# A change to a kernel

A Trainium2 kernel in raw Bass. Each change is traced through the code before it is run; then its result is given, and at the end why.

## The inputs

From the reference program:

~~~python
D_MODEL = 1024
BATCH = 1
SEQ = 512
DEPTH = 2
HEAD_DIM = 64
N_HEADS_A = D_MODEL // (2 * HEAD_DIM)
N_HEADS_B = D_MODEL // (2 * HEAD_DIM)
N_HEADS_C = D_MODEL // (2 * HEAD_DIM)
A_WIDTH = N_HEADS_A * HEAD_DIM
B_WIDTH = N_HEADS_B * HEAD_DIM
HYB_IN = 3 * A_WIDTH + 3 * B_WIDTH + N_HEADS_B
DIFF_QK = 2 * N_HEADS_C * HEAD_DIM
DIFF_V = N_HEADS_C * 2 * HEAD_DIM
D_FF = 2816
CONV_WIDTH = 3
ROPE_THETA = 10000.0
DILATED_PATTERNS = ((128, 1), (512, 4), (2048, 16))
BLOCK_Q = 128
NORM_EPS = 1e-6
SUBLN_EPS = 1e-5
N_EVEN = (DEPTH + 1) // 2
N_ODD = DEPTH // 2
D_MIX = D_MODEL
W_CONV = D_MIX // 4
W_GLA = D_MIX // 4
W_MLA = D_MIX // 4
W_CFM = D_MIX // 4
SC_WIDTH = 3
GLA_HEADS = 4
GLA_DV = W_GLA // GLA_HEADS
GLA_DK = GLA_DV // 2
GLA_LOWRANK = 16
GLA_TAU = 16.0
GLA_CHUNK = 64
MLA_HEADS = 4
MLA_V_DIM = W_MLA // MLA_HEADS
MLA_NOPE = 64
MLA_ROPE = 32
MLA_Q_RANK = 256
MLA_KV_RANK = 128
ROPE_BASE = 10000.0
Q_BLOCK = 128
CFM_WIDTH = 31
FFN_CONV_WIDTH = 3
def setup_inputs(seed=0):
    out = dict(first_inputs(seed))
    for name, value in second_inputs(seed + 1).items():
        if name != "x":
            out[name + "_2"] = value
    return out
def setup_inputs(seed=0):
    import zlib
    import numpy as np
    out = dict(_drawn_inputs(seed))
    spreads = {}
    factors = {'diff_subln': 3.844,
     'ffn_conv_b': 6.098,
     'b_gla_a_2': 8.0,
     'g_gla_head_2': 8.0,
     'g_mla_q_2': 8.0,
     'g_mla_kv_2': 7.305,
     'g_cfm_ln_2': 8.0,
     'b_cfm_ln_2': 8.0,
     'g_branch_2': 5.26}
    for name, (base, spread) in spreads.items():
        noise = np.random.default_rng([zlib.crc32(name.encode()), seed]).standard_normal(out[name].shape)
        drawn = base * np.exp(spread * noise) if base else spread * noise
        out[name] = __import__('jax').numpy.asarray(drawn.astype(out[name].dtype))
    for name, factor in factors.items():
        out[name] = (out[name] * factor).astype(out[name].dtype)
    return out
~~~

## The kernel

This version passes the check below. Parts that the changes do not touch are left out, as marked.

~~~python
import math
from contextlib import ExitStack
import concourse.bass as bass
from concourse import mybir
import numpy as np
F32 = mybir.dt.float32
F32R = mybir.dt.float32r
I32 = mybir.dt.int32
U8 = mybir.dt.uint8
ALU = mybir.AluOpType
ACT = mybir.ActivationFunctionType
P = 128
T = 512
NB = T // P
D = 1024
KD = D // P
FF = 2816
FC = FF // P
HC = FC // 2
DH = 64
# ... lines 21 to 24 left out
NEG, BIG = -1e30, 3e38
W8, W11 = KD * P, HC * P
ROW = 4 * T
ARENA = 21056
PAD = 2
CFM_W = 31
CPAD = CFM_W // 2
GLA_DK, GLA_TAU, RANK = 32, 16.0, 16
GLA_LEVELS = 7
MLA_NOPE, MLA_ROPE = 64, 32
# ... lines 35 to 37 left out
KH = KD // 2
GROUPS = [("hyb_in", B1_IN, W8), ("out0a", KD, KH * P), ("out0b", KD, KH * P), *ffn_groups(0),
          ("diff_in", DIFF_IN, W8), ("out1a", KD, KH * P), ("out1b", KD, KH * P), *ffn_groups(1),
          ("mix_in0", MIX_IN, W8), ("out2a", KD, KH * P), ("out2b", KD, KH * P), *ffn_groups(2),
          ("mix_in1", MIX_IN, W8), ("out3a", KD, KH * P), ("out3b", KD, KH * P), *ffn_groups(3)]
FIRST = {name: sum(t for _, t, _ in GROUPS[:n]) for n, (name, _, _) in enumerate(GROUPS)}
WIDTH = [w for _, t, w in GROUPS for _ in range(t)]
TILES = len(WIDTH)
(M_GA, M_GATE, M_A, M_GK, M_GQ, M_GV, M_CKV, M_CQ, M_KR, M_SC, M_SH, M_SB, M_GG) = (
    0, 1, 3, 5, 6, 7, 9, 10, 12, 13, 15, 17, 19)
# ... lines 48 to 57 left out
        for name, at in SUMS_BEFORE.items():
# ... lines 59 to 68 left out
class Index:
    def __init__(self, n, i=None):
        self.n, self.i, self.slot = n, i, n % 2
    def at(self, k):
        return self.n + k if self.i is None else self.n + k + 2 * self.i
    def turn(self, k=0, by=1):
        v = by * (self.n // 2 + k)
        return v if self.i is None else v + by * self.i
    def after(self, k):
        return Index(self.n + k, self.i)
def pairs(eng, n, count):
    with eng.Fori(0, count // 2) as i:
        yield i, Index(n, i), Index(n + 1, i)
def wait(eng, sem, value):
    if not isinstance(value, int) or value > 0:
        eng.wait_ge(sem, value)
class Link:
    def __init__(self, eng, sem):
        self.eng, self.sem, self.n, self.i, self.per = eng, sem, 0, None, 0
# ... lines 88 to 105 left out
        self.at, self.n = {}, 0
    def add(self, name, columns):
        self.at[name] = self.n
# ... lines 109 to 129 left out
def allocate(nc, ctx):
    b = Buffers()
    def sb(name, shape, dtype=F32):
        return ctx.enter_context(nc.sbuf_tensor(name, shape, dtype))
    b.vec = sb("vec", [P, VEC.n])
    b.glmask = sb("glmask", [P, GLA_LEVELS, P], U8)
    b.aup = sb("aup", [P, P])
# ... lines 137 to 144 left out
    b.raw = sb("raw", [P, 2, W11])
    b.whi = sb("whi", [P, 2, W11], F32R)
    b.wlo = sb("wlo", [P, 2, W11], F32R)
# ... lines 148 to 159 left out
    b.mean = sb("mean", [P, T])
# ... lines 161 to 169 left out
    def at(region, name, shape, dtype=F32, offset=0):
        n = int(np.prod(shape[1:]))
        limit = size if region == arena_at else 2 * KD * T
        assert offset + n <= limit, (name, offset + n, limit)
        return nc.alloc_sbuf_tensor_at(name, shape, dtype, offset=region + 4 * offset), (offset + n + 7) // 8 * 8
    b.n_hi, n = at(low_at, "n_hi", [P, KD, T], F32R)
    b.n_lo, _ = at(low_at, "n_lo", [P, KD, T], F32R, n)
# ... lines 177 to 182 left out
    b.gate, n = at(arena_at, "gate", [P, T + 2 * PAD], F32, n)
    b.up, n = at(arena_at, "up", [P, T + 2 * PAD], F32, n)
    b.heads, _ = at(arena_at, "heads", [P, 16, T], F32R)
    b.qk, n = at(arena_at, "qk", [P, 16, T])
    b.v, n = at(arena_at, "v", [P, NB, D], F32, n)
# ... lines 188 to 191 left out
    b.mx, mx = at(arena_at, "mx", [P, MIX_IN, T])
# ... lines 193 to 200 left out
    b.G, b.X, b.S, b.O = (ctx.enter_context(nc.psum_tensor(f"bank_{x}", [P, 2, T], F32)) for x in "GXSO")
    def sem(name):
        return ctx.enter_context(nc.semaphore(name))
    b.gains_in = sem("gains_in")
    b.square_in = sem("square_in")
    b.tables_in = sem("tables_in")
    b.vec_in = sem("vec_in")
    b.rare_in = sem("rare_in")
    b.x_in = [sem(f"x_in{n}") for n in range(X_LOADS)]
# ... lines 210 to 215 stand in the diff
    b.evacuated = sem("evacuated")
    b.dve_order = sem("dve_order")
    b.act_order = sem("act_order")
    b.acc_ready = sem("acc_ready")
    b.last_ready = sem("last_ready")
# ... lines 221 to 228 left out
    b.gained = sem("gained")
    b.shifted = sem("shifted")
    b.shift_squared = sem("shift_squared")
    b.shift_summed = sem("shift_summed")
# ... lines 233 to 239 stand in the diff
    b.normed = sem("normed")
    b.nhi_ready = sem("nhi_ready")
    b.nlo_ready = sem("nlo_ready")
    b.resid_squared = sem("resid_squared")
# ... lines 244 to 249 left out
    b.posted = sem("posted")
# ... lines 251 to 296 left out
    b.loaded = [sem(f"loaded{k}") for k in range(2)]
# ... lines 298 to 307 left out
    return FIRST[name], next(t for n, t, _ in GROUPS if n == name)
def load_tile(sp, b, g, weights, m, width):
    wait(sp, b.lo_ready, g.at(-1))
    sp.dma_start(b.raw[:, g.slot, 0:width], weights[m]).then_inc(b.loaded[g.slot], 16)
X_LOADS = 4
EARLY_TILES = 8
GAINS = VEC.at["conv_w0"]
SQUARE = CONST.at["ident"]
def load_start(sp, b, weights, x, const, vec, lam, glmask, pos):
# ... lines 317 to 320 left out
    for n in range(X_LOADS):
        rows = slice(n * per, (n + 1) * per)
        sp.dma_start(b.h[:, rows, :], x[rows].rearrange("k p t -> p k t")).then_inc(b.x_in[n], 16)
# ... lines 324 to 339 left out
def load_group(sp, b, name, weights):
    g0, tiles = group_tiles(name)
    width, done = WIDTH[g0], 0
    if g0 == 0:
        done = EARLY_TILES
    for i, g, g_next in pairs(sp, g0 + done, tiles - done):
        load_tile(sp, b, g, weights, 2 * i + done, width)
        load_tile(sp, b, g_next, weights, 2 * i + done + 1, width)
    if (tiles - done) % 2:
        load_tile(sp, b, Index(g0 + tiles - 1), weights, tiles - 1, width)
def split_lo(pool, b, g, width):
    pool.wait_ge(b.hi_ready, g.at(1))
    wait(pool, b.gemm_done, g.at(-1))
    pool.tensor_tensor(b.wlo[:, g.slot, 0:width], b.raw[:, g.slot, 0:width], b.whi[:, g.slot, 0:width],
                       ALU.subtract).then_inc(b.lo_ready, 1)
def split_lo_dve(dve, b, g):
    width = WIDTH[g.n]
    dve.wait_ge(b.hi_ready, g.n + 1)
    dve.tensor_tensor(b.wlo[:, g.slot, 0:width], b.raw[:, g.slot, 0:width], b.whi[:, g.slot, 0:width],
                      ALU.subtract).then_inc(b.lo_ready, 1)
def split_lo_group(pool, b, name):
    g0, tiles = group_tiles(name)
    if name.startswith("out1"):
        return
    if name == "up1a":
        pool.wait_ge(b.lo_ready, g0)
    width, done = WIDTH[g0], 0
    if g0 == 0:
        pool.wait_ge(b.lo_ready, 2)
# ... lines 369 to 379 stand in the diff
            return
        width = WIDTH[g.n]
# ... lines 382 to 397 stand in the diff
    for k in part or range(pieces):
        if ready is not None:
            ready(k)
        w = slice(k * P, (k + 1) * P)
# ... lines 402 to 407 stand in the diff
    gemm(pe, b, g, b.n_hi, b.n_lo, KD)
def first_gemms_n(pe, b, g0, nlo, q=None):
    def ready(k):
        if q is not None and k == KH:
            norm_sum(pe, b, q)
# ... lines 413 to 418 stand in the diff
        pe.matmul(b.S[:, 0, :], b.k["ones"], b.acc[:, :], start=True, stop=True).then_inc(b.sum_done, 1)
    else:
        pe.matmul(b.S[:, 0, :], b.k["ones"], b.acc[:, :], start=True, stop=False)
        pe.wait_ge(b.last_ready, q)
        pe.matmul(b.S[:, 0, :], b.k["ones"], b.sq[:, 0, :], start=False, stop=True).then_inc(b.sum_done, 1)
def rms_scale_act(act, b, link, q):
    exp_and_ln(act)
    act.wait_ge(b.sum_done, q + 1)
    link(act.activation(b.rstd[:, :], b.S[:, 0, :], ACT.Ln, bias=b.eps1, scale=1.0 / D))
    act.activation(b.rstd[:, :], b.rstd[:, :], ACT.Exp, scale=-0.5).then_inc(b.rstd_ready, 1)
def exp_and_ln(act):
    act.preload_act_table_set("natural_log_exp_and_others")
def gained_hi_act(act, b, gain, k):
    act.activation(b.n_hi[:, k, :], b.h[:, k, :], ACT.Copy, scale=v_(b, gain, k)).then_inc(b.nhi_ready, 1)
def gained_lo_dve(dve, b, gain, nhi, k):
    dve.wait_ge(b.nhi_ready, nhi + k + 1)
    dve.scalar_tensor_tensor(b.n_lo[:, k, :], b.h[:, k, :], v_(b, gain, k), b.n_hi[:, k, :], ALU.mult,
                             ALU.subtract).then_inc(b.nlo_ready, 1)
WIDE_ADDS = ("d3", "q1", "q2", "q3", "d4", "q4", "d5", "d6", "q5", "q6")
NARROW_ADDS = ("d3", "q1", "q3", "d5", "q5")
class Norm:
# ... lines 440 to 445 stand in the diff
        self.shifts |= {5: (5,), 6: (6,), 7: (7,)}
    def added(self, name):
        return self.before + self.names.index(name) + 1
NORMS = [Norm(0, "down1b", "ln_in_g", "ln_in_b", 48), Norm(1, "out2b", "ln1_g0", "ln1_b0", 64),
# ... lines 450 to 455 left out
def norm_tile_pe(pe, b, x, m):
    def first(src, start=False):
        return pe.matmul(b.O[:, 0, :], b.k["ones"], src, start=start, stop=False)
# ... lines 459 to 491 left out
    pe.matmul(b.O[:, 0, :], b.k["ones"], b.h[:, 7, :], start=False, stop=True).then_inc(b.first_moment, 1)
    pe.wait_ge(b.shift_squared, 8 * x.n + 8)
    pe.matmul(b.S[:, 1, :], b.k["ones"], square_at(b, x, 7), start=False, stop=True).then_inc(b.second_moment, 1)
def norm_products_pe(pe, b, x, hi, lo, pieces, ready):
    for m in range(KD):
        gemm(pe, b, Index(x.g0 + m), hi, lo, pieces, ready if m == 0 else None)
        norm_tile_pe(pe, b, x, m)
def norm_tile_act(act, b, x, m):
    split_hi(act, b, Index(x.g0 + m + 2))
    if x.plain:
        act.wait_ge(b.evacuated, x.g0 + m + 1)
# ... lines 503 to 505 left out
        act.activation(b.h[:, m, :], b.h[:, m, :], ACT.Copy, scale=v_(b, "final_norm", m)).then_inc(b.gained, 1)
    if m == 2:
        act.wait_ge(b.part_summed, x.n + 1)
        act.activation(b.mean[:, :], b.S[:, 0, :], ACT.Copy, scale=1.0 / (2 * P)).then_inc(b.shift_ready, 1)
# ... lines 510 to 513 left out
        if k >= 5:
            free = {5: "q1", 6: "q1", 7: "q3"} if x.narrow else {5: "q1", 6: "q2", 7: "q3"}
            act.wait_ge(b.shift_summed, x.added(free[k]))
        act.activation(square_at(b, x, k), b.h[:, k, :], ACT.Square).then_inc(b.shift_squared, 1)
def norm_end_act(act, b, x):
# ... lines 519 to 525 stand in the diff
    act.activation(b.rstd[:, :], b.rstd[:, :], ACT.Exp, scale=-0.5).then_inc(b.scale_ready, 1)
    def biased(k):
        if x.split:
# ... lines 529 to 534 stand in the diff
            if k >= 2:
                biased(k - 2)
        else:
            biased(k)
    if x.split:
        biased(KD - 2)
        biased(KD - 1)
def norm_tile_dve(dve, b, x, m):
    n, h = x.n, [b.h[:, k, :] for k in range(KD)]
    def add(dst, one, two, name, before=None, shifted=0, squared=0):
# ... lines 545 to 550 left out
        assert x.names.index(name) >= 0
        dve.tensor_tensor(dst, one, two, ALU.add).then_inc(b.shift_summed, 1)
    residual_dve(dve, b, Index(x.g0 + m), m)
    if m == 1:
        if x.plain:
            dve.wait_ge(b.gained, 2)
        dve.wait_ge(b.evacuated, x.g0 + 2)
        dve.tensor_tensor(b.acc[:, :], h[0], h[1], ALU.add).then_inc(b.part_ready, 1)
    if x.plain and 1 <= m < KD - 1:
        dve.wait_ge(b.plain_squared, m + 1)
        wait(dve, b.plain_summed, m - 1)
# ... lines 562 to 564 left out
    for k in x.shifts.get(m, ()):
        if x.plain:
            dve.wait_ge(b.gained, k + 1)
        dve.wait_ge(b.evacuated, x.g0 + k + 1)
        dve.tensor_tensor(h[k], h[k], b.mean[:, :], ALU.subtract).then_inc(b.shifted, 1)
# ... lines 570 to 584 left out
    if not x.narrow and m == 5:
        add(acc, acc, h[4], "d4", "d3", shifted=5)
        add(total, total, square_at(b, x, 4), "q4", "q3", squared=5)
    if not x.narrow and m == 6:
        add(acc, acc, h[5], "d5", "d4", shifted=6)
# ... lines 590 to 607 stand in the diff
    if x.plain:
        variance.then_inc(b.plain_summed, 1)
# ... lines 610 to 624 stand in the diff
        low(KD - 1)
def products_pe(pe, b, name, hi, lo, pieces, ready):
    g0, tiles = group_tiles(name)
    gemm(pe, b, Index(g0), hi, lo, pieces, ready)
    gemm(pe, b, Index(g0 + 1), hi, lo, pieces)
    for i, g, g_next in pairs(pe, g0 + 2, tiles - 2):
        gemm(pe, b, g, hi, lo, pieces)
        gemm(pe, b, g_next, hi, lo, pieces)
def products_act(act, b, name, gain=None):
    g0, tiles = group_tiles(name)
    width = WIDTH[g0]
    if gain:
        for k in range(tiles):
            split_hi(act, b, Index(g0 + k + 2))
            if k:
                act.wait_ge(b.evacuated, g0 + k)
                gained_hi_act(act, b, gain, k - 1)
        act.wait_ge(b.evacuated, g0 + tiles)
        gained_hi_act(act, b, gain, tiles - 1)
        return
    for i, g, g_next in pairs(act, g0, tiles - 2):
        split_hi(act, b, g.after(2), width)
# ... lines 647 to 649 left out
def products_dve(dve, b, name, alpha):
    g0, tiles = group_tiles(name)
    for i, g, g_next in pairs(dve, g0, tiles):
        for s, x in enumerate((g, g_next)):
            h = b.h[:, bass.ds(2 * i + s, 1), :].rearrange("p a t -> p (a t)")
            dve.wait_ge(b.gemm_done, x.at(1))
            dve.scalar_tensor_tensor(h, h, float(alpha), b.G[:, x.slot, :], ALU.mult, ALU.add).then_inc(b.evacuated, 1)
def squared_products_dve(dve, b, link, name, gain, nhi):
    g0, tiles = group_tiles(name)
    link(dve.memset(b.acc[:, :], 0.0))
    for k in range(tiles):
# ... lines 661 to 664 left out
        dve.wait_ge(b.evacuated, g0 + k + 1)
        link(dve.tensor_tensor(b.sq[:, 0, :], h, h, ALU.mult))
        if k == tiles - 1:
            dve.sem_inc(b.last_ready, 1)
        else:
            link(dve.tensor_tensor(b.acc[:, :], b.acc[:, :], b.sq[:, 0, :], ALU.add))
        if k:
            gained_lo_dve(dve, b, gain, nhi, k - 1)
# ... lines 673 to 686 stand in the diff
            act.wait_ge(b.conv_done, c + 1)
            act.activation(b.silu[:, :], b.conv[:, :], ACT.Silu).then_inc(b.silu_done, 1)
            act.wait_ge(b.prod_done, c + 1)
# ... lines 690 to 705 stand in the diff
def ffn_up_dve(dve, b, link, name, c0, first, taps_at, bias, gate_w, up_w):
    g0, tiles = group_tiles(name)
    def convolve(dst, src, w, c, bias):
        s = taps_at
        if bias:
            link(dve.tensor_scalar(dst[:, :], src[:, s:s + T], v_(b, w, c), v_(b, bias, c), ALU.mult, ALU.add))
        else:
            link(dve.tensor_scalar(dst[:, :], src[:, s:s + T], v_(b, w, c), None, ALU.mult))
        link(dve.scalar_tensor_tensor(dst[:, :], src[:, s + 1:s + 1 + T], v_(b, w, FC + c), dst[:, :], ALU.mult, ALU.add))
        return dve.scalar_tensor_tensor(dst[:, :], src[:, s + 2:s + 2 + T], v_(b, w, 2 * FC + c), dst[:, :], ALU.mult,
                                        ALU.add)
    passes = HC
    with dve.Fori(0, passes) as i:
        link.loop(i, 2 if not up_w else 5)
        g, c = Index(g0, i), first + i
        if not up_w:
            take_scaled(dve, b, g, b.gate[:, PAD:PAD + T])
        dve.wait_ge(b.evacuated, g.at(1))
        convolve(b.conv, b.gate, gate_w, c, bias).then_inc(b.conv_done, 1)
        if not up_w:
            take_scaled(dve, b, Index(g0 + 1, i), b.up[:, PAD:PAD + T])
        dve.wait_ge(b.evacuated, g.at(2))
        up = b.up[:, PAD:PAD + T]
        if up_w:
            link(convolve(b.conv_up, b.up, up_w, c, None))
            up = b.conv_up[:, :]
        dve.wait_ge(b.silu_done, c0 + i + 1)
        dve.tensor_tensor(b.prod[:, :], b.silu[:, :], up, ALU.mult).then_inc(b.prod_done, 1)
        dve.wait_ge(b.act_hi, c0 + i + 1)
        dve.tensor_tensor(b.a_lo[:, bass.ds(i, 1), :].rearrange("p a t -> p (a t)"), b.prod[:, :],
                          b.a_hi[:, bass.ds(i, 1), :].rearrange("p a t -> p (a t)"), ALU.subtract).then_inc(b.act_lo, 1)
    link.end(passes)
def ffn_pe(pe, b, f, nlo, q=None, norm=None):
    for half, tag in enumerate("ab"):
        ffn_up_pe(pe, b, f"up{f}{tag}", nlo, None if half else q)
        c0 = FC * f + HC * half
        ready = lambda k: pe.wait_ge(b.act_lo, c0 + k + 1)
# ... lines 743 to 747 left out
    for half, tag in enumerate("ab"):
# ... lines 749 to 760 left out
    for half, tag in enumerate("ab"):
# ... lines 762 to 772 left out
def transpose_pe(pe, b, g, p, src):
    pe.wait_ge(b.evacuated, g.at(1))
    wait(pe, b.x_free[p.slot], p.turn())
    for j in range(NB):
        mm = pe.transpose(b.X[:, p.slot, j * P:(j + 1) * P], src[:, j * P:(j + 1) * P], b.k["ident"])
# ... lines 778 to 782 left out
def keep_v_dve(dve, b, p, v, f):
    dve.wait_ge(b.posted, p.at(1))
    dst = v[:, :, bass.ds(f * P, P)]
# ... lines 786 to 826 left out
    link(act.activation(forget(b, 3), forget(b, 2), ACT.Exp, scale=-1.0))
# ... lines 828 to 837 left out
def input_gemm_pe(pe, b, a, n, part=None):
# ... lines 839 to 875 left out
    for n, part in a.parts.get(step, ()):
# ... lines 877 to 891 left out
    tiles = [(x, o) for o in range(2) for x in "qk"]
# ... lines 893 to 900 left out
    a.tiles, a.lead, a.roped = tiles, lead, roped
    a.parts, a.ends, a.follows = {}, {}, {0: [lead - 1]}
    for at, (n, k) in enumerate((n, k) for n in range(lead, len(tiles)) for k in range(KD)):
# ... lines 904 to 923 left out
class Attention:
# ... lines 925 to 942 left out
    def scores(self, b, h, i, branch):
        rows = slice(0, MLA_NOPE + MLA_ROPE)
# ... lines 945 to 955 left out
    def rows(self, h):
# ... lines 957 to 963 left out
def attention_pe(pe, b, a, taken, also=lambda step: None):
    for step in range(a.steps):
        u, w, t = step, step - a.lag - 1, step - a.lag
        if u < a.units:
            h, i = a.unit(u)
            for branch in range(a.branches):
                wait(pe, b.masked, max(a.read(u - 3 + a.branches, branch), a.masked0))
                products = a.scores(b, h, i, branch)
                for n, (q, k) in enumerate(products):
                    mm = pe.matmul(a.bank(b, u, branch)[:, 0:a.keys(i)], q, k, start=(n == 0), stop=(n == len(products) - 1))
            mm.then_inc(b.scored, 1)
        if 0 <= w < a.units and w % a.group == a.group - 1:
# ... lines 976 to 979 left out
            for j in range(NB):
                first = j * P if a.causal else 0
                for h in heads:
                    mm = pe.matmul(b.O[a.rows(h), (a.out0 + out) % 2, first:T], a.values(b, h, j), a.pt(b, h)[:, j, first:T],
# ... lines 984 to 986 left out
        if 0 <= t < a.units:
# ... lines 988 to 991 left out
            for j in range(a.keys(i) // P):
                mm = pe.transpose(b.X[:, p.slot, j * P:(j + 1) * P], a.probs(b, t)[:, j * P:(j + 1) * P], b.k["ident"])
# ... lines 994 to 1054 left out
        self.n, self.at, self.nlo = n, at, (8, 32)[n]
# ... lines 1056 to 1060 left out
class HybridPairs:
    def __init__(self, post):
        self.n, self.pairs, self.lag, self.buffers, self.group = 0, 8, LAG[0], 3, NB
        self.units = self.pairs * NB
        self.steps = self.units + self.lag + 3
        self.g0 = FIRST["hyb_in"]
# ... lines 1067 to 1083 left out
    def rows(self, x):
# ... lines 1085 to 1098 left out
        self.g0 = FIRST["diff_in"]
# ... lines 1100 to 1127 left out
def hyb_scores_pe(pe, b, a, u):
# ... lines 1129 to 1132 left out
    for x in range(2):
        q, k = b.qk[a.rows(x), a.tile(o), i * P:(i + 1) * P], b.qk[a.rows(x), a.tile(o) + 4, 0:a.keys(i)]
        mm = pe.matmul(b.S[:, x, 0:a.keys(i)], q, k, start=True, stop=True)
    mm.then_inc(b.scored, 1)
def hyb_values_pe(pe, b, a, o):
# ... lines 1138 to 1142 left out
    for j in range(NB):
        for x in range(2):
            h = 2 * o + x
            mm = pe.matmul(b.O[a.rows(x), o % 2, j * P:T], b.v[:, j, h * DH:(h + 1) * DH], b.pt[:, x, j, j * P:T],
# ... lines 1147 to 1149 left out
def hyb_transposes_pe(pe, b, a, t):
    o, i = a.unit(t)
    for x in range(2):
# ... lines 1153 to 1155 left out
        for j in range(i + 1):
            mm = pe.transpose(b.X[:, p.slot, j * P:(j + 1) * P], b.probs[:, a.small(t, x), j * P:(j + 1) * P], b.k["ident"])
# ... lines 1158 to 1192 left out
    for i, g, g_next in pairs(pe, x.b + 2, KD - 2):
# ... lines 1194 to 1238 left out
def hyb_attention_dve(dve, b, link):
    a, outa = ATT_HYB, FIRST["out0a"]
    for step in range(a.steps):
# ... lines 1242 to 1248 left out
        for x in range(2):
            if u < a.units:
# ... lines 1251 to 1258 left out
                dve.tensor_tensor_reduce(out=b.probs[:, n, 0:keys], in0=b.S[:, x, 0:keys], in1=a.mask(b, o, i, x)[:, 0:keys],
                                         scale=-1.0, scalar=BIG, op0=ALU.add, op1=ALU.min,
# ... lines 1261 to 1321 left out
def diff_scores_pe(pe, b, a, u):
# ... lines 1323 to 1327 left out
    for x in range(2):
        rows = slice(DH * x, DH * x + DH)
        mm = pe.matmul(b.S[:, x, 0:a.keys(i)], b.qk[rows, h, i * P:(i + 1) * P], b.qk[rows, KD + h, 0:a.keys(i)],
                       start=True, stop=True)
    mm.then_inc(b.scored, 1)
def diff_values_pe(pe, b, a, h):
# ... lines 1334 to 1336 left out
    for j in range(NB):
        mm = pe.matmul(b.O[:, h % 2, j * P:T], b.v[:, j, h * P:(h + 1) * P], b.pt[:, h % 2, j, j * P:T], start=(j == 0),
                       stop=(j == NB - 1), skip_group_check=True)
    mm.then_inc(b.headed, 1)
def diff_transposes_pe(pe, b, a, t):
# ... lines 1342 to 1345 left out
    for j in range(i + 1):
        mm = pe.transpose(b.X[:, p.slot, j * P:(j + 1) * P], b.probs[:, a.small(t, 0), j * P:(j + 1) * P], b.k["ident"])
# ... lines 1348 to 1483 left out
    for part in TWO_PI:
# ... lines 1485 to 1495 left out
FAR = (GLA_LEVELS, GLA_LEVELS + 1)
LEVELS = (*FAR, *range(GLA_LEVELS))
# ... lines 1498 to 1500 left out
        for part in range(2 if level == FAR[1] else 1):
# ... lines 1502 to 1504 left out
SCAN = scan_uses()
SCAN_ACT = sum(u[3] == "act" for u in SCAN)
SCAN_DVE = len(SCAN) - SCAN_ACT
# ... lines 1508 to 1514 left out
def scan_scores_pe(pe, b, l, which):
# ... lines 1516 to 1522 left out
    for first in range(uses[0], uses[-1] + 1, 4):
        part = SCAN[first][2]
        for n in range(first, first + 4):
            if n >= 4:
                who = SCAN[n - 4][3]
                done = l * (SCAN_ACT if who == "act" else SCAN_DVE) + scan_count(n - 3, who)
                pe.wait_ge(b.g_copy_act if who == "act" else b.g_copy_dve, done)
        for j in range(2 if which == FAR[1] else NB):
            for n in range(first, first + 4):
                h = SCAN[n][1]
                out, rows = scan_bank(b, n), slice(GLA_DK * h, GLA_DK * (h + 1))
                if which == FAR[1]:
                    s, t, width = 2 * part + j, 2 * P * (1 - part), 2 * P
                else:
                    s, t, width = j, (j ^ 1 if which == FAR[0] else j) * P, P
                mm = pe.matmul(out[:, j * width:(j + 1) * width], k[rows, s * P:(s + 1) * P], q[rows, t:t + width],
# ... lines 1539 to 1541 left out
def scan_copy_act(act, b, l, which):
    for n in scan_range(which):
        level, h, part, who = SCAN[n]
        act.wait_ge(b.g_score, l * len(SCAN) + n + 1)
        at = h * NB * T
        bank = scan_bank(b, n)
        if level == "same":
            act.activation(b.scores_t[:, at:at + NB * (T + P)].rearrange("p (j w) -> p j w", w=T + P)[:, :, 0:P],
                           bank.rearrange("p (j c) -> p j c", j=NB), ACT.Copy).then_inc(b.g_copy_act, 1)
# ... lines 1551 to 1555 left out
        else:
            o = at + 2 * part * T + (1 - part) * 2 * P
            act.activation(strided(b.scores_t, o, T, 2, 2 * P), bank.rearrange("p (j c) -> p j c", j=2),
                           ACT.Copy).then_inc(b.g_copy_act, 1)
# ... lines 1560 to 1564 left out
def scan_decays_dve(dve, b, link, l, turn):
    half = 2 ** LEVELS[turn]
# ... lines 1567 to 1578 left out
def scan_exp_act(act, b, l, turn):
    act.wait_ge(b.g_diff, l * len(LEVELS) + turn + 1)
    x = b.decayed[:, turn % 2, :, :]
    act.activation(x, x, ACT.Exp, scale=1.0 / GLA_TAU).then_inc(b.g_exp, 1)
def gla_pool(pool, b, l):
    for turn in range(len(LEVELS)):
        pool.wait_ge(b.g_exp, l * len(LEVELS) + turn + 1)
        x = b.decayed[:, turn % 2, :, :]
        pool.tensor_tensor(x, x, b.mx[:, M_GK:M_GQ + 1, :], ALU.mult).then_inc(b.g_op, 1)
def scan_mask_dve(dve, b, l, level):
    for n, (lev, h, _, _) in enumerate(SCAN):
# ... lines 1590 to 1592 left out
        at = h * NB * T
        dst = b.scores_t[:, at:at + NB * (T + P)].rearrange("p (j w) -> p j w", w=T + P)[:, :, 0:P]
# ... lines 1595 to 1599 left out
        dve.copy_predicated(dst, mask, scan_bank(b, n).rearrange("p (j c) -> p j c", j=NB)).then_inc(b.g_copy_dve, 1)
def x_at(l, name, n=0):
    return Index(POST_MIX + MIX_POSTS * l + MIX_ORDER.index((name, n)))
def free_bank(pe, b, p):
    wait(pe, b.x_free[p.slot], p.turn())
def taken_out(eng, b, p):
    eng.wait_ge(b.x_free[p.slot], p.turn(1))
def ones_pe(pe, b, p, ones, tiles):
    free_bank(pe, b, p)
    for n, x in enumerate(tiles):
        mm = pe.matmul(b.X[:, p.slot, :], b.k[ones], x, start=(n == 0), stop=(n == len(tiles) - 1))
    mm.then_inc(b.posted, 1)
def mla_k(b, h):
    return b.mla_k3[:, :] if h == 3 else b.mx[:, (M_GA, M_GATE, M_GATE + 1)[h], :]
MLA_SCALE = (MLA_NOPE + MLA_ROPE) ** -0.5
ATT_MLA = [Attention(2 + l, 4, 1, False, 2, [x_at(l, "ATT", u).n for u in range(16)]) for l in range(LAYERS)]
BRANCHES = ((0, M_SB), (1, M_GK), (3, M_A), (2, M_GV))
SCAN_TILE = 7
LATE_TILES = 19
MIX_OUT_STEP = 14
TAPS = (9, 3, 3, 1, 1, 1, 1, 1, 1, 1, 4, 4)
def mixer_pe(pe, b, l):
# ... lines 1622 to 1635 stand in the diff
        if turn == 0:
            pe.wait_ge(b.evacuated, g0 + M_GQ + 1)
            scan_scores_pe(pe, b, l, "same")
        if turn == 3:
            for j in range(2):
                transpose_pe(pe, b, Index(g0 + M_GV + j), x_at(l, "VG", j), b.mx[:, M_GV + j, :])
        if turn == 7:
            pe.wait_ge(b.mla_sq, 3 * (l + 1))
            ones_pe(pe, b, x_at(l, "SUMS"), "ones", [b.sq[:, 0, :]])
            ones_pe(pe, b, x_at(l, "SUMS", 1), "ones", [b.sq[:, 1, :], b.mixed[:, 0, :]])
# ... lines 1646 to 1648 left out
    for m in range(4):
        p = x_at(l, "UKV", m)
        free_bank(pe, b, p)
        pe.matmul(b.X[:, p.slot, :], b.ukv[:, m * P:(m + 1) * P], b.mx[:, M_CKV, :], start=True,
                  stop=True).then_inc(b.posted, 1)
    tile(LATE_TILES - 2)
    for m in range(3):
        p = x_at(l, "UQ", m)
        free_bank(pe, b, p)
        for k in range(2):
            mm = pe.matmul(b.X[:, p.slot, :], b.uq[:, k, m * P:(m + 1) * P], b.mx[:, M_CQ + k, :], start=(k == 0),
                           stop=(k == 1))
        mm.then_inc(b.posted, 1)
# ... lines 1662 to 1669 left out
    for pair in range(2):
        for j in range(NB):
            for h in (2 * pair, 2 * pair + 1):
                rows, at = slice(DH * (h % 2), DH * (h % 2) + DH), (h * NB + j) * T
                mm = pe.matmul(b.O[rows, pair, :], b.mx[:, M_GV + pair, j * P + DH * (h % 2):j * P + DH * (h % 2) + DH],
                               b.scores_t[:, at:at + T], start=(j == 0), stop=(j == NB - 1), skip_group_check=True)
                if j == NB - 1:
                    mm.then_inc(b.g_pv, 1)
# ... lines 1678 to 1680 left out
    def also(step):
# ... lines 1682 to 1690 left out
        for name, at in SUMS_BEFORE.items():
# ... lines 1692 to 1696 left out
            elif name == "VAR":
                pe.wait_ge(b.cfm_sq, 2 * (l + 1))
                ones_pe(pe, b, x_at(l, "VAR"), "ones", [b.mixed[:, 0, :], b.mixed[:, 1, :]])
            elif name == "HEAD":
                for j in range(2):
                    pe.wait_ge(b.head_sq, 2 * l + j + 1)
                    ones_pe(pe, b, x_at(l, "HEAD", j), "ones64", [b.mixed[:, j, :]])
            else:
                branch_sum_pe(pe, b, l, int(name[-1]))
    attention_pe(pe, b, ATT_MLA[l], lambda k: wait(pe, b.out_taken, 2 * l + k if k > 0 else 0), also)
    for part in (range(KH // 2), range(KH // 2, KH)):
        for m in range(2):
            mix_out_pe(pe, b, l, "b", m, part)
    for m in range(2, KD):
        mix_out_pe(pe, b, l, "b", m, range(KH))
        norm_tile_pe(pe, b, NORMS[2 * l + 1], m)
def mix_out_pe(pe, b, l, half, m, part):
    at = KH * (half == "b")
    gemm(pe, b, Index(FIRST[f"out{2 + l}{half}"] + m), b.n_hi, b.n_lo, KH,
         (lambda k: pe.wait_ge(b.nlo_ready, 56 + 24 * l + at + k + 1)) if m == 0 else None, part, at, at)
def branch_sum_pe(pe, b, l, n):
    pe.wait_ge(b.br_sq, 8 * l + 2 * n + 2)
    ones_pe(pe, b, x_at(l, f"BRANCH{n}"), "ones", [b.sq[:, 0, :], b.sq[:, 1, :]])
def mixer_pool(pool, b, l):
# ... lines 1721 to 1727 stand in the diff
                pool.wait_ge(b.evacuated, g0 + M_GQ + 1)
            x = b.decayed[:, turn % 2, :, :]
            pool.tensor_tensor(x, x, b.mx[:, M_GK:M_GQ + 1, :], ALU.mult).then_inc(b.g_op, 1)
def mixer_act(act, b, link, l, mixw):
    g0 = FIRST[f"mix_in{l}"]
    if l:
        act.wait_ge(b.headed, HEADS0[3])
    act.dma_start(b.uq[:, :, :], mixw[l, :, 0:6 * P].rearrange("p (k m) -> p k m", k=2)).then_inc(b.mix_w_in, 16)
    act.dma_start(b.ukv[:, :], mixw[l, :, 6 * P:10 * P]).then_inc(b.mix_w_in, 16)
    act.dma_start(b.aup[:, :], mixw[l, :, 10 * P:11 * P]).then_inc(b.mix_w_in, 16)
    exp_and_ln(act)
# ... lines 1739 to 1745 stand in the diff
    for d in range(2):
        p = x_at(l, "AUP", d)
        act.wait_ge(b.posted, p.at(1))
        act.activation(b.gate_in[:, d, :], b.X[:, p.slot, :], ACT.Identity, bias=v_(b, f"gla_b{l}", d)).then_inc(b.x_free[p.slot], 1)
    x = b.gate_in[:, 2:4, :]
    act.wait_ge(b.gate_abs, l + 1)
    link(act.activation(x, x, ACT.Exp, scale=-1.0))
    act.activation(x, x, ACT.Ln, bias=b.one).then_inc(b.gate_log, 1)
    tile(2)
    act.wait_ge(b.evacuated, g0 + M_GATE + 2)
# ... lines 1756 to 1765 left out
    for turn, level in enumerate(LEVELS):
        tile(SCAN_TILE + turn)
# ... lines 1768 to 1772 left out
        if turn == 6:
            act.wait_ge(b.evacuated, g0 + M_CQ + 2)
            for src, dst in ((M_CKV, b.sq[:, 0, :]), (M_CQ, b.sq[:, 1, :]), (M_CQ + 1, b.mixed[:, 0, :])):
                act.activation(dst, b.mx[:, src, :], ACT.Square).then_inc(b.mla_sq, 1)
        if turn == 7:
            for d, (dst, n) in enumerate(((b.rstd, P), (b.mean, 2 * P))):
                p = x_at(l, "SUMS", d)
                act.wait_ge(b.posted, p.at(1))
                act.activation(dst[:, :], b.X[:, p.slot, :], ACT.Ln, bias=b.eps2, scale=1.0 / n).then_inc(b.x_free[p.slot], 1)
            for d, dst in enumerate((b.rstd, b.mean)):
                taken_out(act, b, x_at(l, "SUMS", d))
                act.activation(dst[:, :], dst[:, :], ACT.Exp, scale=-0.5).then_inc(b.mla_rs, 1)
# ... lines 1785 to 1787 left out
    for m in range(4):
        p = x_at(l, "UKV", m)
        act.wait_ge(b.posted, p.at(1))
        if m < 2:
            act.activation(mla_k(b, 2 * m)[0:MLA_NOPE], b.X[0:MLA_NOPE, p.slot, :], ACT.Copy)
            act.activation(mla_k(b, 2 * m + 1)[0:MLA_NOPE], b.X[MLA_NOPE:, p.slot, :], ACT.Copy).then_inc(b.x_free[p.slot], 1)
        else:
            act.activation(b.mixed[:, m - 2, :], b.X[:, p.slot, :], ACT.Copy).then_inc(b.x_free[p.slot], 1)
    tile(LATE_TILES - 2)
    for m in range(3):
        p = x_at(l, "UQ", m)
        act.wait_ge(b.posted, p.at(1))
        if m < 2:
            act.activation(b.mla_q[0:MLA_NOPE, 2 * m, :], b.X[0:MLA_NOPE, p.slot, :], ACT.Copy, scale=MLA_SCALE)
            act.activation(b.mla_q[0:MLA_NOPE, 2 * m + 1, :], b.X[MLA_NOPE:, p.slot, :], ACT.Copy,
                           scale=MLA_SCALE).then_inc(b.x_free[p.slot], 1)
        else:
            act.activation(b.mx[:, M_CKV, :], b.X[:, p.slot, :], ACT.Copy, scale=MLA_SCALE).then_inc(b.x_free[p.slot], 1)
# ... lines 1806 to 1809 left out
    def also(step):
        if step < 2 * (MIX_IN - LATE_TILES) and step % 2:
            tile(LATE_TILES + step // 2)
        if step == 2:
            for j, dst in enumerate((b.rstd, b.mean)):
                p = x_at(l, "HEAD", j)
                act.wait_ge(b.posted, p.at(1))
# ... lines 1817 to 1868 left out
def branch_squares_act(act, b, l, n):
    number, tile = BRANCHES[n]
    done, count = {0: (b.y_a, l + 1), 1: (b.y_b, 2 * (l + 1)), 3: (b.y_d, 2 * (l + 1)), 2: (b.out_taken, 2 + 2 * l)}[number]
# ... lines 1872 to 1912 left out
def mla_rope_dve(dve, b, link, l):
    high = slice(MLA_NOPE, MLA_NOPE + MLA_ROPE)
    for n, x in enumerate((b.mx[:, M_CKV, :], b.mx[:, M_KR, :])):
# ... lines 1916 to 1920 left out
        for h in range(4):
            rows, dst = (slice(MLA_ROPE * h, MLA_ROPE * (h + 1)), b.mla_q[high, h, :]) if n == 0 else (high, mla_k(b, h)[high])
# ... lines 1923 to 1925 left out
    g0 = FIRST[f"mix_in{l}"]
# ... lines 1927 to 2028 left out
        for n, (scale, low) in enumerate(((8, 10), (10, 12), (16, 18))):
# ... lines 2030 to 2163 left out
    for name, width in (("rot64", DH), ("rot32", MLA_ROPE)):
# ... lines 2165 to 2187 left out
def ffn_arrays(n, up, down):
    gate_up = up.reshape(D, 2, FC, P).transpose(0, 2, 1, 3).reshape(D, 2 * FF)
# ... lines 2190 to 2221 left out
def hybrid_columns(kind, o):
    width = 512
# ... lines 2224 to 2226 left out
def arrays_of(x):
# ... lines 2228 to 2233 left out
    for l in range(LAYERS):
# ... lines 2235 to 2239 left out
        rows = [x["w_out_2"][l][2 * P * n:2 * P * (n + 1)] for n, _ in BRANCHES]
# ... lines 2241 to 2244 left out
        aup = np.zeros((P, P), np.float32)
# ... lines 2246 to 2262 left out
~~~

## The check

Each version is built for the chip and then run in the instruction-level simulator with its race detector on. The run must end, and the outputs must be finite and agree with the reference within bounds. A version can fail by a data race, a semaphore race, a deadlock, NaN or inf, wrong values, a read of memory that it has not written, or a refusal by the build. The simulator fills memory that was never written with NaN and refuses most reads of bytes that still belong to an earlier tile. The race detector takes semaphore waits and drains, with what follows from them, as order. Queue order serves between TensorE's matmuls and transposes, except in the row-tile case below; on another engine it does not order a compute instruction's write after an earlier compute instruction's read, whatever the distance. It also counts as data races, when nothing orders them, two engines on one PSUM bank and 32-partition quadrant, reads included; two matmuls from different row tiles of one tiling mode into one bank and quadrant; and two Pool instructions in which different Q7 cores both read or both write the same 16 partitions, the cores being counted from each operand's start partition. A wait on an engine's compute instruction covers its earlier compute instructions. Most reads of SBUF or PSUM bytes last written under another tensor's name are refused, padding included.

## Change 1, to the kernel above

~~~diff
--- before.py
+++ after.py
@@ -210,6 +210,9 @@
     b.x_squared = sem("x_squared")
     b.mix_w_in = sem("mix_w_in")
     b.stored = sem("stored")
+    b.half_free = sem("half_free")
+    b.half_hi = sem("half_hi")
+    b.half_lo = sem("half_lo")
     b.hi_ready = sem("hi_ready")
     b.lo_ready = sem("lo_ready")
     b.gemm_done = sem("gemm_done")
@@ -233,7 +236,6 @@
     b.first_moment = sem("first_moment")
     b.second_moment = sem("second_moment")
     b.moment_squared = sem("moment_squared")
-    b.moment_ready = sem("moment_ready")
     b.variance_ready = sem("variance_ready")
     b.scale_ready = sem("scale_ready")
     b.centred = sem("centred")
@@ -369,11 +371,35 @@
         done = 2
     if name == "diff_in":
         tiles = DVE_SPLITS - g0
+    if name in RAMPS:
+        done = 4
+        for m in range(2):
+            split_lo(pool, b, Index(g0 + m), width)
+        for m in range(2):
+            ramp_lo(pool, b, name, m)
     for i, g, g_next in pairs(pool, g0 + done, tiles - done):
         split_lo(pool, b, g, width)
         split_lo(pool, b, g_next, width)
     if (tiles - done) % 2:
         split_lo(pool, b, Index(g0 + tiles - 1), width)
+RAMPS = ("mix_in0", "up2a", "mix_in1", "up3a")
+HALF = W8 // 2
+def ramp_lo(pool, b, name, m):
+    g = Index(FIRST[name] + 2 + m)
+    pool.wait_ge(b.half_hi, 2 * RAMPS.index(name) + m + 1)
+    pool.tensor_tensor(b.wlo[:, g.slot, 0:HALF], b.raw[:, g.slot, 0:HALF], b.whi[:, g.slot, 0:HALF],
+                       ALU.subtract).then_inc(b.half_lo, 1)
+    pool.wait_ge(b.hi_ready, g.n + 1)
+    pool.tensor_tensor(b.wlo[:, g.slot, HALF:W8], b.raw[:, g.slot, HALF:W8], b.whi[:, g.slot, HALF:W8],
+                       ALU.subtract).then_inc(b.lo_ready, 1)
+def ramp_first_hi(act, b, name, m):
+    g = Index(FIRST[name] + 2 + m)
+    act.wait_ge(b.loaded[g.slot], 16 * (g.n // 2 + 1))
+    act.wait_ge(b.half_free, 2 * RAMPS.index(name) + m + 1)
+    act.activation(b.whi[:, g.slot, 0:HALF], b.raw[:, g.slot, 0:HALF], ACT.Copy).then_inc(b.half_hi, 1)
+def ramp_second_hi(act, b, g):
+    act.wait_ge(b.gemm_done, g.n - 1)
+    act.activation(b.whi[:, g.slot, HALF:W8], b.raw[:, g.slot, HALF:W8], ACT.Copy).then_inc(b.hi_ready, 1)
 def split_hi(act, b, g, width=None):
     if width is None:
         if g.n >= TILES:
@@ -382,16 +408,18 @@
     act.wait_ge(b.loaded[g.slot], g.turn(1, 16) if g.i is None else 16 * (g.n // 2 + 1) + 16 * g.i)
     wait(act, b.gemm_done, g.at(-1))
     act.activation(b.whi[:, g.slot, 0:width], b.raw[:, g.slot, 0:width], ACT.Copy).then_inc(b.hi_ready, 1)
-def take(act, b, g, dst, scale=1.0, lead=True, width=None):
+def take(act, b, g, dst, scale=1.0, lead=True, width=None, ramp=False):
     act.wait_ge(b.gemm_done, g.at(1))
     act.activation(dst, b.G[:, g.slot, :], ACT.Copy, scale=scale).then_inc(b.evacuated, 1)
-    if lead:
+    if ramp:
+        ramp_second_hi(act, b, g.after(2))
+    elif lead:
         split_hi(act, b, g.after(2), width)
 def take_scaled(dve, b, g, dst, scale=1.0):
     dve.wait_ge(b.gemm_done, g.at(1))
     dve.scalar_tensor_tensor(dst, b.G[:, g.slot, :], float(scale), b.rstd[:, :], ALU.mult, ALU.mult).then_inc(b.evacuated, 1)
-def gemm(pe, b, g, hi, lo, pieces, ready=None, part=None, hi_at=0, lo_at=0):
-    if part is None or part[0] == 0:
+def gemm(pe, b, g, hi, lo, pieces, ready=None, part=None, hi_at=0, lo_at=0, half=False, start=True):
+    if start and (part is None or part[0] == 0):
         pe.wait_ge(b.lo_ready, g.at(1))
         wait(pe, b.evacuated, g.at(-1))
     out = b.G[:, g.slot, :]
@@ -402,6 +430,8 @@
         pe.matmul(out, b.whi[:, g.slot, w], hi[:, hi_at + k, :], start=(k == 0), stop=False)
         pe.matmul(out, b.whi[:, g.slot, w], lo[:, lo_at + k, :], start=False, stop=False)
         mm = pe.matmul(out, b.wlo[:, g.slot, w], hi[:, hi_at + k, :], start=False, stop=(k == pieces - 1))
+    if half:
+        mm.then_inc(b.half_free, 1)
     if part is None or part[-1] == pieces - 1:
         mm.then_inc(b.gemm_done, 1)
 def gemm_n(pe, b, g):
@@ -413,6 +443,20 @@
         pe.wait_ge(b.nlo_ready, nlo + k + 1)
     gemm(pe, b, Index(g0), b.n_hi, b.n_lo, KD, ready)
     gemm_n(pe, b, Index(g0 + 1))
+def ramp_gemms_n(pe, b, name, nlo):
+    g0 = FIRST[name]
+    for k in range(KD):
+        pe.wait_ge(b.nlo_ready, nlo + k + 1)
+        for m in range(2):
+            gemm(pe, b, Index(g0 + m), b.n_hi, b.n_lo, KD, None, range(k, k + 1), half=(k == KH - 1))
+def ramp_next_n(pe, b, name, m, between=lambda: None):
+    g = Index(FIRST[name] + 2 + m)
+    pe.wait_ge(b.half_lo, 2 * RAMPS.index(name) + m + 1)
+    wait(pe, b.evacuated, g.at(-1))
+    gemm(pe, b, g, b.n_hi, b.n_lo, KD, None, range(KH), start=False)
+    between()
+    pe.wait_ge(b.lo_ready, g.at(1))
+    gemm(pe, b, g, b.n_hi, b.n_lo, KD, None, range(KH, KD))
 def norm_sum(pe, b, q):
     pe.wait_ge(b.acc_ready, q + 1)
     if q == 0:
@@ -440,6 +484,7 @@
     def __init__(self, n, group, gain, bias, nhi, split=True):
         self.n, self.g0, self.gain, self.bias, self.nhi, self.split = n, FIRST[group], gain, bias, nhi, split
         self.narrow, self.plain = group.startswith("out"), n == 0
+        self.ramp = RAMPS[n] if split else None
         self.names = NARROW_ADDS if self.narrow else WIDE_ADDS
         self.before = (n // 2 + n % 2) * len(WIDE_ADDS) + n // 2 * len(NARROW_ADDS)
         self.shifts = {3: (0, 1, 2), 4: (3, 4)} if self.narrow else {3: (0, 1, 2, 3), 4: (4,)}
@@ -519,7 +564,6 @@
     n = x.n
     act.wait_ge(b.first_moment, n + 1)
     act.activation(b.acc[:, :], b.O[:, 0, :], ACT.Square, scale=1.0 / D).then_inc(b.moment_squared, 1)
-    act.activation(b.mean[:, :], b.O[:, 0, :], ACT.Copy, scale=1.0 / D).then_inc(b.moment_ready, 1)
     act.wait_ge(b.variance_ready, n + 1)
     act.activation(b.rstd[:, :], b.rstd[:, :], ACT.Ln, bias=b.zero if x.plain else b.eps2).then_inc(b.scale_ready, 1)
     act.wait_ge(b.scale_ready, 2 * n + 1)
@@ -529,6 +573,8 @@
             act.wait_ge(b.nlo_ready, x.nhi + k + 1)
         act.activation(b.h[:, k, :], b.h[:, k, :], ACT.Identity, bias=v_(b, x.bias, k)).then_inc(b.h_ready, 1)
     for k in range(KD):
+        if x.ramp and k >= KD - 2:
+            ramp_first_hi(act, b, x.ramp, k - KD + 2)
         act.wait_ge(b.normed, 8 * n + k + 1)
         if x.split:
             act.activation(b.n_hi[:, k, :], b.h[:, k, :], ACT.Identity, bias=v_(b, x.bias, k)).then_inc(b.nhi_ready, 1)
@@ -590,18 +636,20 @@
         add(acc, acc, h[6], "d6", "d5", shifted=7)
         add(total, total, square_at(b, x, 5), "q5", "q4", squared=6)
         add(total, total, square_at(b, x, 6), "q6", "q5", squared=7)
-AHEAD = 3
+AHEAD = (2, 5)
 def norm_end_dve(dve, b, x):
     n, h = x.n, [b.h[:, k, :] for k in range(KD)]
     def centre(k):
-        dve.tensor_tensor(h[k], h[k], b.mean[:, :], ALU.subtract).then_inc(b.centred, 1)
+        dve.scalar_tensor_tensor(h[k], b.O[:, 0, :], -1.0 / D, h[k], ALU.mult, ALU.add).then_inc(b.centred, 1)
     def low(k):
         dve.wait_ge(b.nhi_ready, x.nhi + k + 1)
         dve.scalar_tensor_tensor(b.n_lo[:, k, :], h[k], v_(b, x.bias, k), b.n_hi[:, k, :], ALU.add,
                                  ALU.subtract).then_inc(b.nlo_ready, 1)
+    dve.wait_ge(b.first_moment, n + 1)
     if x.plain:
-        dve.wait_ge(b.first_moment, n + 1)
         dve.tensor_scalar(b.mixed[:, 1], b.O[:, 1, :], EPS2 / D, EPS1 * EPS2, ALU.mult, ALU.add).then_inc(b.plain_summed, 1)
+    for k in range(AHEAD[0]):
+        centre(k)
     dve.wait_ge(b.moment_squared, n + 1)
     dve.wait_ge(b.second_moment, n + 1)
     variance = dve.scalar_tensor_tensor(b.rstd[:, :], b.S[:, 1, :], 1.0 / D, b.acc[:, :], ALU.mult, ALU.subtract)
@@ -610,15 +658,14 @@
         dve.wait_ge(b.plain_summed, 8)
         variance = dve.tensor_tensor(b.rstd[:, :], b.rstd[:, :], b.mixed[:, 1], ALU.add)
     variance.then_inc(b.variance_ready, 1)
-    dve.wait_ge(b.moment_ready, n + 1)
-    for k in range(AHEAD):
+    for k in range(*AHEAD):
         centre(k)
     dve.wait_ge(b.scale_ready, 2 * n + 2)
     for k in range(KD):
         dve.wait_ge(b.centred, 8 * n + k + 1)
         dve.scalar_tensor_tensor(h[k], h[k], v_(b, x.gain, k), b.rstd[:, :], ALU.mult, ALU.mult).then_inc(b.normed, 1)
-        if k + AHEAD < KD:
-            centre(k + AHEAD)
+        if k + AHEAD[1] < KD:
+            centre(k + AHEAD[1])
         if x.split and k:
             low(k - 1)
     if x.split:
@@ -673,14 +720,21 @@
     gained_lo_dve(dve, b, gain, nhi, tiles - 1)
 def ffn_up_pe(pe, b, name, nlo, q):
     g0, tiles = group_tiles(name)
-    first_gemms_n(pe, b, g0, nlo, q)
-    for i, g, g_next in pairs(pe, g0 + 2, tiles - 2):
+    done = 2
+    if name in RAMPS:
+        ramp_gemms_n(pe, b, name, nlo)
+        for m in range(2):
+            ramp_next_n(pe, b, name, m)
+        done = 4
+    else:
+        first_gemms_n(pe, b, g0, nlo, q)
+    for i, g, g_next in pairs(pe, g0 + done, tiles - done):
         gemm_n(pe, b, g)
         gemm_n(pe, b, g_next)
 def ffn_up_act(act, b, name, c0):
     g0, tiles = group_tiles(name)
     scaled = c0 < 2 * FC
-    def chunk(g, g_next, c, j, width, width_next):
+    def chunk(g, g_next, c, j, width, width_next, ramp=False):
         if scaled:
             split_hi(act, b, g.after(2), width)
             split_hi(act, b, g_next.after(2), width_next)
@@ -690,16 +744,16 @@
             act.activation(b.a_hi[:, j, :], b.prod[:, :], ACT.Copy).then_inc(b.act_hi, 1)
             return
         wait(act, b.conv_done, c)
-        take(act, b, g, b.gate[:, PAD:PAD + T], width=width)
+        take(act, b, g, b.gate[:, PAD:PAD + T], width=width, ramp=ramp)
         wait(act, b.prod_done, c)
-        take(act, b, g_next, b.up[:, PAD:PAD + T], width=width_next)
+        take(act, b, g_next, b.up[:, PAD:PAD + T], width=width_next, ramp=ramp)
         act.wait_ge(b.conv_done, c + 1)
         act.activation(b.silu[:, :], b.conv[:, :], ACT.Silu).then_inc(b.silu_done, 1)
         act.wait_ge(b.prod_done, c + 1)
         act.activation(b.a_hi[:, j, :], b.prod[:, :], ACT.Copy).then_inc(b.act_hi, 1)
     if not scaled:
         act.wait_ge(b.evacuated, g0)
-    chunk(Index(g0), Index(g0 + 1), c0, 0, W8, W8)
+    chunk(Index(g0), Index(g0 + 1), c0, 0, W8, W8, name in RAMPS)
     with act.Fori(0, HC - 2) as i:
         chunk(Index(g0 + 2, i), Index(g0 + 3, i), c0 + 1 + i, bass.ds(i + 1, 1), W8, W8)
     chunk(Index(g0 + tiles - 2), Index(g0 + tiles - 1), c0 + HC - 1, HC - 1, None, None)
@@ -1622,14 +1676,17 @@
     g0 = FIRST[f"mix_in{l}"]
     def tile(m):
         gemm_n(pe, b, Index(g0 + m))
-    first_gemms_n(pe, b, g0, 48 + 24 * l)
-    pe.wait_ge(b.mix_w_in, 48 * (l + 1))
-    pe.wait_ge(b.evacuated, g0 + M_GA + 1)
-    for d in range(2):
-        p, rows = x_at(l, "AUP", d), slice(32 * d, 32 * d + RANK)
-        free_bank(pe, b, p)
-        pe.matmul(b.X[:, p.slot, :], b.aup[rows, :], b.mx[rows, M_GA, :], start=True, stop=True).then_inc(b.posted, 1)
-    for m in range(2, SCAN_TILE):
+    ramp_gemms_n(pe, b, f"mix_in{l}", 48 + 24 * l)
+    def gate_up():
+        pe.wait_ge(b.mix_w_in, 48 * (l + 1))
+        pe.wait_ge(b.evacuated, g0 + M_GA + 1)
+        for d in range(2):
+            p, rows = x_at(l, "AUP", d), slice(32 * d, 32 * d + RANK)
+            free_bank(pe, b, p)
+            pe.matmul(b.X[:, p.slot, :], b.aup[rows, :], b.mx[rows, M_GA, :], start=True, stop=True).then_inc(b.posted, 1)
+    ramp_next_n(pe, b, f"mix_in{l}", 0, gate_up)
+    ramp_next_n(pe, b, f"mix_in{l}", 1)
+    for m in range(4, SCAN_TILE):
         tile(m)
     for turn, level in enumerate(LEVELS):
         tile(SCAN_TILE + turn)
@@ -1721,7 +1778,10 @@
     g0 = FIRST[f"mix_in{l}"]
     for m in range(MIX_IN):
         turn = m - SCAN_TILE
-        split_lo(pool, b, Index(g0 + m), W8)
+        if m in (2, 3):
+            ramp_lo(pool, b, f"mix_in{l}", m - 2)
+        else:
+            split_lo(pool, b, Index(g0 + m), W8)
         if 0 <= turn < len(LEVELS):
             pool.wait_ge(b.g_exp, l * len(LEVELS) + turn + 1)
             if turn == 0:
@@ -1739,7 +1799,7 @@
     def tile(m):
         if m == M_SB:
             act.wait_ge(b.g_score, len(SCAN) * (l + 1))
-        take(act, b, Index(g0 + m), b.mx[:, m, :], GLA_DK ** -0.5 if m == M_GQ else 1.0)
+        take(act, b, Index(g0 + m), b.mx[:, m, :], GLA_DK ** -0.5 if m == M_GQ else 1.0, ramp=m < 2)
     act.wait_ge(b.evacuated, g0)
     tile(0)
     tile(1)
~~~

### Trace

1. The hunks in order.
   - Three semaphores are added: `half_free`, `half_hi`, `half_lo`. `moment_ready` is removed.
   - `split_lo_group` gets a `RAMPS` branch, with new `ramp_lo`, `ramp_first_hi` and `ramp_second_hi` on `whi`/`wlo` halves of 512 columns.
   - `take` gains `ramp`; `gemm` gains `half` and `start`.
   - `ramp_gemms_n` and `ramp_next_n` are new PE loops over G slots 0/1.
   - `Norm.ramp` is added. `norm_end_act` drops the `b.mean` copy and inserts `ramp_first_hi` at k=6,7.
   - `norm_end_dve` centres straight from `b.O[:, 0, :]`, with two centres before the variance and three after.
   - `ffn_up_pe`, `ffn_up_act`, `mixer_pe`, `mixer_pool` and `mixer_act` use the ramp.

2. Norm numbering. `NORMS[0]` is "down1b" with nhi 48 and feeds `mix_in0`. `NORMS[1]` is "out2b", nhi 64, feeding `up2a`. `NORMS[2]` should feed `mix_in1` and `NORMS[3]` `up3a`. `RAMPS[n]` matches that order. A last norm has `split=False`, giving ramp None, so index 4 is not read. `mixer_pe` waits at 48+24*l, consistent with 48 and 72.

3. PE ramp for `mix_in0`. For each k, `gemm(..., range(k,k+1))` runs for m=0 then m=1. At k=0, `part[0]==0` gives the `lo_ready` and `evacuated` waits: m=0 waits `lo_ready>=g0+1`, m=1 `g0+2` and `evacuated>=g0`. Does the order allow both before any `gemm_done` of this group? Tiles g0 and g0+1 split hi on `gemm_done>=g0-1` and `g0`, reached by the previous group. The previous group's last two tiles on ACT run `split_hi(x.g0+m+2)` in `norm_tile_act`, so both are issued before the norm end. Pool splits them first in both paths. The two accumulations sit in different banks ([P,2,T] fp32 is one bank per slot), so `start` on one does not clear the other's bits. `start=(k==0)` depends on the global k, and the left-out line between defines no other start.

4. `half_free`. At k==3 each m increments, m=0 first: counts 1 and 2 for ramp 0, then 3,4 and so on. `2*index+m+1` matches. The increment on PE at piece 3 covers earlier matmuls reading `whi` columns 0:512 (pieces 0..3 are 4*128=512=HALF). Later pieces read 512:1024. The free half is therefore unread after k=3.

5. ACT position. `ramp_first_hi` for m=0 comes at k=6, before `normed` piece 6. It waits `half_free>=1`, which needs PE at k=3, which needs `nlo_ready` nhi+4. Low(3) on DVE is issued after `normed(4)` and needs `nhi_ready` nhi+4, from ACT k=3. Is there a cycle? ACT has issued nhi 0..5 by k=6. DVE low(3) precedes k=5. DVE at low(k) needs ACT up to k only, and low(3) needs `normed(4)`, DVE itself. The ACT body also runs `biased(k-2)` waiting `nlo_ready` nhi+k-1; at k=5 that is low(3), present on DVE after normed(4). No cycle. m=1 at k=7 needs `half_free>=2`: the same k=3.
   Loaded: `load_tile` for g0+2 waits `lo_ready>=g-1=g0+1`, met by Pool early. `16*(g.n//2+1)` is the per-slot total. The raw slot of g0+2 reloads once tile g0 is split, and `split_hi` used the same wait. Good.

6. WAR on `whi` against Pool reads. `ramp_first_hi` overwrites `whi` of slot g0 while Pool's `split_lo(g0)` read it. `half_free` follows PE's wait on `lo_ready>=g0+1`, so that read is ordered. The second half in `ramp_second_hi` waits `gemm_done>=g.n-1`=g0+1, tile g0 complete. `take` just waited the same value. For m=1: g.n-1=g0+2, complete too.

7. `ramp_lo`. It writes `wlo[0:HALF]` after `half_hi>=1`, which follows `half_free`, following PE reads of `wlo` pieces 0..3 (the increment is on the `wlo` matmul). The second half waits `hi_ready>=g.n+1`=g0+3, from `ramp_second_hi` after `gemm_done`. Raw reuse: `load_tile(g0+4)` waits `lo_ready>=g0+3`. That comes from Pool's second half, covering its first. Does it also cover ACT's read of raw? `half_hi` and `hi_ready` were waited by Pool. Ordered. In `split_lo_group`, done=4 and Pool does two full then two ramp, parity kept: up tiles 22, 18 remaining.
   Can `hi_ready` order break? `ramp_first_hi` does not touch it, so g0+3 arises only from the take of g0. Fine.

8. `ramp_next_n` m=0: waits `half_lo>=1`, `evacuated>=g0+1` (g.at(-1)), pieces 0..3, then `lo_ready>=g0+3`. Pieces 4..7 use part[0]=4, no start wait; part[-1]=7 fires `gemm_done`. Does G[slot0] evacuate before that? ACT take(g0) increments, then runs the second hi. m=1 is alike: `evacuated>=g0+2`. In the mixer, `gate_up` between needs `evacuated>=g0+M_GA+1`=g0+1, already met, and `mix_w_in`, started by ACT DMAs at the start of `mixer_act`. AUP uses X banks with `aup` rows of 16 at partitions 0 and 32, thus row tiles 0 and 1, into different X slots if d gives different slots; this same pair existed before. `gate_up` now interrupts an open group in G, another bank. Is there a row-tile conflict? G banks differ from X, so none.
   AUP posting order: `x_at` indices are AUP first; no other X post moves before it.

9. ACT in `mixer_act`: tile(0) and tile(1) with ramp, `m<2`. tile(0) takes g0, second hi for g0+2; tile(1), g0+3. tile(2) onward `split_hi(g0+4)`. Good. But does AUP evacuation on ACT sit before tile(2)? It needs AUP posted, which is behind PE's first half of tile 2, which needs `half_lo>=1` (Pool, from `half_hi`, already issued in `norm_end_act`) and `evacuated>=g0+1`. Pool's `mixer_pool` at m=2 waits `half_hi`, then `hi_ready` g0+3, given by tile(0). No cycle.
   `act.wait_ge(evacuated, g0)` is met by the norm.

10. FFN: `chunk(..., name in RAMPS)` for up2a. Not-scaled must hold: f=2 gives c0=2*FC, so `scaled` is false. For up2b it is not a ramp, as before. Inside `ffn_up_pe`, `q` for f=2 is unused in the ramp; the old `first_gemms_n` used it only for `norm_sum`, and scaled groups 0/1 carry q. ACT's first take waits `conv_done>=c0`, then gemm g0. The second take waits `prod_done>=c0`. PE after tiles g0 and g0+1 uses `evacuated>=g0+1`. No cycle.
    ACT's old final `split_hi` for g0+2 and g0+3 lives in chunk only, so no duplication.

11. The removed mean. The centres read `b.O[:, 0, :]` on DVE after `first_moment>=n+1`. ACT simultaneously reads `b.O[:, 0, :]` in the Square that increments `moment_squared`. Is there a bank conflict? In the old code ACT did Square then Copy, and DVE's plain read was `b.O[:, 1, :]`, another bank, under `first_moment`. Now `centre(0)` and `centre(1)` are issued straight after `wait_ge(first_moment)`, before `wait_ge(moment_squared)`. ACT waits only on `first_moment` as well, then reads bank O slot 0, all quadrants. Both are two engines reading one PSUM bank with nothing between. ACT's Square carries only `act.wait_ge(b.first_moment, n+1)`; DVE's `plain_summed` is not waited by ACT in `norm_end_act`. The Trainium skill's PSUM page says reads against reads on one bank and quadrant by two engines collide, and the check counts it. Nothing orders them.

12. Remaining centres. k=2..4 come after `moment_squared`, ordered against Square. ACT later reads no O in the norm end. The next PE write of O slot 0 comes after the norm, via `nlo_ready` beyond all centres. `h[k]` for k=7: `first_moment` covers PE's read of `h[:,7]`. The Square of h on ACT precedes `second_moment`, but the first centres cover only h[0], h[1]; their squares were summed earlier, being shifted at m=3.
    The scalar_tensor_tensor with one PSUM input and one SBUF input is legal, and the value h − O/D is right.

13. Weighing. The ramp handshakes close by count: the riskiest, `ramp_first_hi` over `whi`, closes at `half_free`. The unordered pair is ACT Square against DVE `centre(0)`/`centre(1)` on O bank 0, present at every norm and under any schedule since both start from the same `first_moment` increment. No deadlock or wrong value is met earlier. The forecast is a data race in the form of a PSUM bank conflict at the first norm.

Verdict before the run: it fails with a data race (chance of passing: 4 in 100).

### Result

The version failed with a data race.

~~~text
PsumBankConflict: PSUM bank conflict (core 0): Activation READ(bank_O) and the earlier DVE READ(bank_O) both use PSUM bank 6, partitions 0-31, and nothing orders them: the earlier instruction is DVE instruction #1161 and engine Activation is only synchronized with DVE instructions through #1158.
Prior Instruction I-14428 : DVE TensorScalarPtr out=[dt.float32@h_set+512:[[4096, 128], [1, 512]]] in=[dt.float32@bank_O_set:[[1024, 128], [1, 512]], -0.0009765625, dt.float32@h_set+512:[[4096, 128], [1, 512]]] op0=AluOpType.mult reverse0=False op1=AluOpType.add reverse1=False apply_transpose=False is_tensor_scalar_addr=False is_scalar_tensor_tensor=True is_tensor_tensor_scan=False negate_second_output=False  update:S[centred]++1
Current Instruction I-11106 : ACT Activation wait:S[first_moment]>=1 out=[dt.float32@acc_set:[[512, 128], [1, 512]]] in=[dt.float32@bank_O_set:[[1024, 128], [1, 512]], 0, 0.0009765625, 0] func=ActivationFunctionType.Square  update:S[moment_squared]++1
~~~

## Trying a fix

Step 11 found this. The message's DVE #1161, counted on `centred`, is `centre(1)` on `h` at offset 512, reading `bank_O`; the Activation is the `Square` counted on `moment_squared`. `centre(0)` has the same slip. Both need the `moment_squared` wait first; the other printed `bank_O` centres already follow it.

~~~diff
--- before.py
+++ after.py
@@ -649,7 +649,7 @@
     if x.plain:
         dve.tensor_scalar(b.mixed[:, 1], b.O[:, 1, :], EPS2 / D, EPS1 * EPS2, ALU.mult, ALU.add).then_inc(b.plain_summed, 1)
+    dve.wait_ge(b.moment_squared, n + 1)
     for k in range(AHEAD[0]):
         centre(k)
-    dve.wait_ge(b.moment_squared, n + 1)
     dve.wait_ge(b.second_moment, n + 1)
     variance = dve.scalar_tensor_tensor(b.rstd[:, :], b.S[:, 1, :], 1.0 / D, b.acc[:, :], ALU.mult, ALU.subtract)
~~~

All eight centres now follow the `Square`, and ACT reads `b.O` no more in the norm end. Two centres still precede the `second_moment` wait. ACT's `Square` waits only on `first_moment`, so the moved wait closes no cycle, and no count changes. The same wait covers ACT's earlier reads of `h`. What remains is a fault that the early stop hid, in the half-tile handshakes or in left-out lines; those handshakes close by count. Chance of passing: 88 in 100.

The patched version passed the check.

The pass confirms the moved wait and, in the simulator, the ramp handshakes behind it; the patched version was not run on a chip. It cures the fault: the two early centres now start after the `Square`'s read and still stand before the `second_moment` wait. It gives up their overlap with that read. Another place to mend is ACT, where the `Square` could instead wait for both centres on `centred`. No run tested a ramp hunk alone.

## Why change 1 failed

Two engines may not use one PSUM bank and 32-partition quadrant unordered, reads included; the check states this, and a shared wait on the producing matmul orders neither reader after the other. The Trainium skill's PSUM page measured a ScalarE read with a VectorE read raising `PSUM_COLLISION` and returning wrong data when they overlap, so a chip can return wrong data here; this kernel was not run on a chip.

Before the change `centre` read `b.mean`, an SBUF copy made by ScalarE and guarded by `moment_ready`.

The trace in hindsight. The forecast was right. Step 11 decided it, and it holds: it set the two `first_moment` waits side by side and noted that `centre(0)` and `centre(1)` precede the `moment_squared` wait. The ramp counts in steps 3 to 10 are consistent with the patched version, which passes with no ramp line altered. Step 3 speaks of a left-out line in `gemm`, which is false: the function is printed whole between the listing and the diff, and `start=(k == 0)` stands as the step reads it. Step 2 rested on left-out `NORMS` entries, and step 12 on unseen lines for where the squares lie, when they are summed and when PE next writes O; the patched version's pass bears these out for the simulator only.

To carry over. When a change replaces an SBUF copy of a PSUM value by direct reads from a second engine, check that the new reads and the first engine's reads of the same bank and quadrant are ordered, whichever comes first, since a shared wait on the producing matmul does not order two readers.
